# A change to a kernel

A Trainium2 kernel in Tile. Each change is traced through the code before it is run; then its result is given, and at the end why.

## The inputs

From the reference program:

~~~python
D_MODEL = 1024
BATCH = 1
SEQ = 1024
DEPTH = 1
DEC_BATCH = 8
DEC_SEQ = 8
PAST_LEN = 4096
PAGE_SIZE = 128
HEAD_DIM = 64
ATTN_W = D_MODEL // 2
CONV_W = D_MODEL // 4
POOL_W = D_MODEL - ATTN_W - CONV_W
MIX_W = ATTN_W + CONV_W + POOL_W
N_Q_HEADS = ATTN_W // HEAD_DIM
N_KV_HEADS = 2
Q_PER_KV = N_Q_HEADS // N_KV_HEADS
KV_W = N_KV_HEADS * HEAD_DIM
N_BRANCH = 3
CONV_HEADS = CONV_W // HEAD_DIM
CONV_K = 3
CONV_BUF = CONV_K - 1
POOL_WINDOWS = (2, 4, 8, 16)
POOL_GROUPS = len(POOL_WINDOWS)
POOL_GW = POOL_W // POOL_GROUPS
POOL_BUF = max(POOL_WINDOWS) - 1
CMP_BLOCK = 32
CMP_STRIDE = 16
SLC_BLOCK = 64
N_SLC = 16
WINDOW = 512
SLC_QBLOCK = 64
WIN_QBLOCK = 128
FFN_HIDDEN = -(-(8 * D_MODEL) // (3 * 256)) * 256
IN_WIDTHS = (ATTN_W,) + (KV_W,) * 6 + (N_Q_HEADS * N_BRANCH,) + (CONV_W,) * 3 + (POOL_W,)
IN_W = sum(IN_WIDTHS)
IN_SPLITS = tuple(np.cumsum(IN_WIDTHS)[:-1].tolist())
EPS = 1e-6
NEG = -1e30
FORCE = 1e4
ATTN_SCALE = HEAD_DIM ** -0.5
~~~

The reference program's inputs, by name, type and shape:

~~~text
x_prompt: float32 [1, 1024, 1024]
x_sample: float32 [8, 8, 1024]
cache_nsa_kv: float32 [1, 320, 128, 4, 2, 64]
state_win_kv: float32 [1, 8, 512, 2, 2, 64]
state_conv: float32 [1, 8, 2, 256]
state_pool: float32 [1, 8, 15, 256]
page_table: int32 [8, 32]
c_prompt: float32 [1, 1024]
c_sample: float32 [8, 1024]
norm_mix: float32 [1, 1024]
norm_ffn: float32 [1, 1024]
w_ada: float32 [1, 1024, 6144]
b_ada: float32 [1, 6144]
w_in: float32 [1, 1024, 2328]
w_out: float32 [1, 1024, 1024]
q_norm: float32 [1, 64]
k_norm: float32 [1, 3, 64]
cmp_pe: float32 [1, 2, 32, 64]
cmp_w1: float32 [1, 2, 2048, 64]
cmp_w2: float32 [1, 2, 64, 64]
conv_w: float32 [1, 3, 256]
conv_bias: float32 [1, 256]
pool_w: float32 [1, 4, 64, 64]
pool_scale: float32 [1, 256]
w_up: float32 [1, 1024, 5632]
w_down: float32 [1, 2816, 1024]
~~~

## The kernel

This version passes the check below. Parts that the changes do not touch are left out, as marked.

~~~python
from contextlib import ExitStack
import concourse.bass as bass
import concourse.tile as tile
from concourse import mybir
from concourse._compat import with_exitstack
F32 = mybir.dt.float32
F32R = mybir.dt.float32r
BF16 = mybir.dt.bfloat16
I32 = mybir.dt.int32
AF = mybir.ActivationFunctionType
OP = mybir.AluOpType
AX = mybir.AxisListType
PSUM = bass.MemoryType.PSUM
DRAM = bass.MemoryType.DRAM
P = 128
D = 1024
KT = D // P
SEQ = 1024
# ... lines 19 to 23 left out
HALF = 272
# ... lines 25 to 57 left out
class Kernel:
# ... lines 59 to 72 left out
    def run(self, *tasks):
        for prio, gen in tasks:
            self.spawn(prio, gen)
        while self.tasks:
            now = self.t["pe"]
            task = min((x for x in self.tasks if x[1] + MARGIN <= now), key=lambda x: x[0](), default=None)
            if task is None:
                task = min(self.tasks, key=lambda x: x[1])
                self.t["pe"] = max(now, task[1])
            try:
                task[1] = next(task[2]) or 0.0
            except StopIteration:
                self.tasks.remove(task)
# ... lines 86 to 93 left out
    def take(self, tag):
        f = self.free[tag]
        f.remove(min(f))
        return self.bank(tag)
# ... lines 98 to 129 left out
    def evac(self, out, in_, n, ready=None):
        r = self.t["pe"] if ready is None else ready
        if max(self.t["act"], r) + 0.06 + n * 0.00083 <= max(self.t["dve"], r) + 0.07 + n * 0.00104:
            self.nc.scalar.activation(out, in_, AF.Copy)
# ... lines 134 to 142 left out
    def split(self, hi, lo, src, n, ready=0.0, eng="dve"):
        self.last_hi = self.nc.scalar.activation(hi, src, AF.Copy)
        r = self.use("act", 0.09 + n * 0.00084, ready)
        return self.combine(lo, src, hi.bitcast(F32), OP.subtract, n, r, eng)
    def bank(self, tag="b"):
        return self.ps.tile([P, 512], F32, name="bank", tag=tag, bufs=self.tags[tag])
# ... lines 149 to 157 left out
    def constants(self):
# ... lines 159 to 167 left out
        nc.sync.dma_start(self.pt, i["ptab"])
        self.load = load
        ident = c.tile([P, P], F32, name="ident")
        nc.gpsimd.memset(ident, 0.0)
        nc.gpsimd.affine_select(out=ident, in_=ident, compare_op=OP.not_equal, fill=1.0, base=0,
                                pattern=[[-1, P]], channel_multiplier=1)
        self.ident = ident
        self.mean_d = c.tile([P, P], F32, name="mean_d")
        nc.vector.memset(self.mean_d, 1.0 / D)
        self.mean_h = c.tile([P, P], F32, name="mean_h")
        nc.vector.memset(self.mean_h, 0.0)
        nc.vector.memset(self.mean_h[0:64, 0:64], 1.0 / 64)
        nc.vector.memset(self.mean_h[64:128, 64:128], 1.0 / 64)
        self.eps = c.tile([P, 1], F32, name="eps")
        nc.vector.memset(self.eps, EPS)
        self.kgain = load("kgain", [P, 3])
        self.pe = load("peT", [P, 2, KT, 2])
        self.w2 = load("w2", [P, 64])
    def constants2(self):
        nc, c, load = self.nc, self.c, self.load
        self.bada = load("bada", [P, 6, KT])
        self.norm1 = load("norm1", [P, KT])
# ... lines 190 to 206 stand in the diff
            for k, wd in enumerate((2, 4, 8, 16)):
                h = slice(64 * (k % 2), 64 * (k % 2) + 64)
                nc.vector.tensor_scalar(pm[h, k // 2], pc[h], float(wd), None, op0=OP.min)
            nc.vector.reciprocal(self.pcnt, pm)
    def masks(self, c):
        nc = self.nc
        with self.pool("ctmp") as tp:
            z = tp.tile([P, P], F32, name="z")
            nc.gpsimd.memset(z, 0.0)
            def mask(out, n, pattern, base, cm, op):
                m = tp.tile([P, P], F32, name="m", bufs=3)
                nc.gpsimd.affine_select(out=m[:, :n], in_=z[:, :n], compare_op=op, fill=NEG, base=base,
                                        pattern=pattern, channel_multiplier=cm)
                nc.vector.tensor_copy(out, m[:, :n])
            self.m_slc = c.tile([P, SEQ], BF16, name="m_slc")
            nc.gpsimd.memset(self.m_slc, 0.0)
            mask(self.m_slc[:, SEQ - P:], P, [[-1, P]], 0, 1, OP.is_ge)
            self.m_edge = c.tile([P, 5 * P], BF16, name="m_edge")
            nc.gpsimd.memset(self.m_edge, 0.0)
            mask(self.m_edge[:, :P], P, [[1, P]], 0, -1, OP.is_gt)
            nc.vector.tensor_copy(self.m_edge[:, 4 * P:], self.m_slc[:, SEQ - P:])
            self.m_cmp = c.tile([P, 63], BF16, name="m_cmp")
# ... lines 229 to 234 left out
    def constants3(self, c):
        nc = self.nc
        tp = c
        ti = tp.tile([P, 1], I32, name="ti")
        nc.gpsimd.iota(ti, pattern=[[0, 1]], base=0, channel_multiplier=1)
        t7 = tp.tile([P, 1], I32, name="t7")
        nc.vector.tensor_scalar(t7, ti, 7, None, op0=OP.bitwise_and)
        tv = tp.tile([P, 1], F32, name="tv")
        nc.vector.tensor_copy(tv, t7)
        di = tp.tile([P, P], I32, name="di")
        nc.gpsimd.iota(di, pattern=[[1, P]], base=P, channel_multiplier=-1)
        d7 = tp.tile([P, P], I32, name="d7")
        nc.vector.tensor_scalar(d7, di, 7, None, op0=OP.bitwise_and)
        eq = tp.tile([P, P], F32, name="eq")
# ... lines 249 to 254 left out
        a = tp.tile([P, 4, 64], F32, name="a")
# ... lines 256 to 258 left out
        ge = tp.tile([P, 4, 64], F32, name="ge")
        nc.vector.tensor_scalar(ge, a, 0.0, None, op0=OP.is_ge)
        ok = tp.tile([P, 4, 64], F32, name="ok")
# ... lines 262 to 264 left out
        w = tp.tile([P, 8], F32, name="w")
# ... lines 266 to 270 left out
        si = tp.tile([P, 4, 2, 8, 8], F32, name="si")
# ... lines 272 to 276 left out
        hi = tp.tile([P, 8], F32, name="hi")
        for b2 in range(2):
            nc.gpsimd.iota(hi[64 * b2:64 * b2 + 64], pattern=[[-8, 8]], base=0, channel_multiplier=1,
                           allow_small_or_imprecise_dtypes=True)
        hg = tp.tile([P, 8], F32, name="hg")
        nc.vector.tensor_scalar(hg, hi, 0.0, None, op0=OP.is_ge)
        self.hind = c.tile([P, 8], F32, name="hind")
        nc.vector.scalar_tensor_tensor(self.hind, hi, 7.0, hg, op0=OP.is_le, op1=OP.mult)
    def square_sum(self, pool, ss, x, k, n, ready, width=384, eng="dve"):
        nc = self.nc
        sq = ss if k == 0 else pool.tile([P, width], F32, name="n_t", bufs=3)
        nc.scalar.activation(sq[:, :n], x, AF.Square)
        r = self.use("act", 0.09 + n * 0.00084, ready, table="silu")
        if k:
            r = self.combine(ss[:, :n], ss[:, :n], sq[:, :n], OP.add, n, r, eng)
        return r + 0.1
    def ordered(self, eng, f):
        with self.tc.issue_after(self.order[eng].ins) if eng in self.order else ExitStack():
            self.order[eng] = f()
        return self.order[eng]
    def front(self, h, np_, ap, tp):
        nc, i = self.nc, self.i
        self.order = {}
        A = lambda *a, **k: self.ordered("act", lambda: nc.scalar.activation(*a, **k))
        V = lambda name, *a, **k: self.ordered("dve", lambda: getattr(nc.vector, name)(*a, **k))
        M = lambda *a: self.ordered("pe", lambda: self.mm(*a))
        X = lambda dst, src: self.ordered("sp", lambda: nc.sync.dma_start(dst, src))
        ct = ap.tile([P, KT, 32], F32, name="ct")
        nc.scalar.dma_start(ct, i["cT"])
        self.sc = self.c.tile([P, KT, 32], F32, name="sc")
# ... lines 307 to 313 stand in the diff
        work = lambda: np_.tile([P, 384], F32, name="n_t", bufs=2)
        size = [384, 384, SEQ - CHUNKS[2][0]]
        def x_load(c):
            c0, n = CHUNKS[c]
            X(x[c], i["xT"][:, :, c0:c0 + n])
        def ada_load(y):
            wada[y] = []
            for g in range(4):
                t = ap.tile([P, 2, 256], F32, name="wada", bufs=12)
                X(t, i["wada"][(4 if y < 4 else 0) + g, :, y % 4 * 2:y % 4 * 2 + 2, :])
                wada[y].append(t)
        def token_load(y):
            raw.append(self.stream_tile().rearrange("p a b -> p (a b)")[:, 0:1120].rearrange("p (k m) -> p k m", k=4))
            X(raw[y], i["wtok"][:, y * 4:y * 4 + 4])
        def ada(y, acc):
            for k in range(2):
                for g in range(4):
                    M(acc[32 * g:32 * g + 32, 0:256], self.sc[:, y % 4 * 2 + k, :], wada[y][g][:, k, :],
                      y % 4 + k == 0, y % 4 + k == 4)
            del wada[y]
        def ada_rows(acc):
            t = ap.tile([P, 256], F32, name="ada_s")
            A(t, acc[:, 0:256], AF.Copy)
            return t
        def ada_turn(t, r):
            tr = self.bank()
            for j in range(2):
                self.ordered("pe", lambda: self.tr(tr[:, j * P:(j + 1) * P], t[:, j * P:(j + 1) * P]))
            for j in range(2):
                V("tensor_tensor", self.mod[:, r].rearrange("p (g j) b -> p j g b", j=2)[:, j],
                  tr[:, j * P:(j + 1) * P].rearrange("p (g m) -> p g m", m=32)[:, :, 0:9],
                  self.bada[:, r].rearrange("p (g j) -> p j g", j=2)[:, j][:, :, None].to_broadcast([P, 4, 9]), op=OP.add)
        def square(c, k):
            n = CHUNKS[c][1]
            t = ss if k == 0 else work()[:, :n]
            A(t[:, :n], x[c][:, k, :n], AF.Square)
            if k:
                V("tensor_tensor", ss[:, :n], ss[:, :n], t, op=OP.add)
        def hi(c, k):
            A(h[c][0][:, k, :size[c]], x[c][:, k, :size[c]], AF.Copy)
        def lo(c, k):
            V("tensor_tensor", h[c][1][:, k, :size[c]], x[c][:, k, :size[c]], h[c][0][:, k, :size[c]].bitcast(F32),
              op=OP.subtract)
        def starts(c):
            return 0, P, CHUNKS[c][1] - P
        def sums(c):
            m = self.bank()
            for q, a in enumerate(starts(c)):
                M(m[:, q:q + 1], ss[:, a:a + P], self.mean_d[:, 0:1], True, True)
            A(rt[c], m[:, 0:3], AF.Sqrt, bias=self.eps[:, 0:1])
            V("reciprocal", rt[c], rt[c])
            b = self.pair384(1)
            V("tensor_copy", b.rearrange("p (q m) -> p q m", q=3), rt[c][:, :, None].to_broadcast([P, 3, P]))
            return b
        def spread(c, b):
            n = CHUNKS[c][1]
            m = self.bank()
            for q, a in enumerate(starts(c)):
                z = slice(starts(c)[q - 1] + P - a if q else 0, P)
                M(m[:, a + z.start:a + P], b[z, q * P:q * P + P], self.ident[z, z], True, True)
            rs[c] = self.pair384(2 + c % 2)
            A(rs[c][:, :n], m[:, :n], AF.Copy)
        def scaled(c, k):
            n = size[c]
            V("scalar_tensor_tensor", x[c][:, k, :n], x[c][:, k, :n], s[:, k, 0:1], rs[c][:, :n], op0=OP.mult, op1=OP.mult)
        def hi2(c, k):
            A(h[c][0][:, k, :size[c]], x[c][:, k, :size[c]], AF.Identity, bias=sh[:, k, 0:1])
        def lo2(c, k):
            V("scalar_tensor_tensor", h[c][1][:, k, :size[c]], x[c][:, k, :size[c]], sh[:, k, 0:1],
              h[c][0][:, k, :size[c]].bitcast(F32), op0=OP.add, op1=OP.subtract)
        w = [tp.tile([P, KT, 280], F32R, name="wt_" + z) for z in ("hi", "lo")]
        def token(j, ks=range(KT), acc=None):
            acc = self.bank() if acc is None else acc
            c, a = j // 3, j % 3 * P
            for k in ks:
                for u, v in ((0, 0), (0, 1), (1, 0)):
                    M(acc[:, :280], h[c][u][:, k, a:a + P], w[v][:, k], k == u == v == 0, k == KT - 1 and u == 1)
            return acc
# ... lines 392 to 398 stand in the diff
        x_load(0)
        for y in range(3):
            ada_load(y)
        ss = self.pair384(0)
        for k in range(KT):
            square(0, k)
            hi(0, k)
            lo(0, k)
        acc = self.bank()
        ada(0, acc)
        ada_load(3)
        token_load(0)
        token_load(1)
        x_load(1)
        ada(1, acc)
        x_load(2)
        ada_load(4)
        ada(2, acc)
        b = sums(0)
        ada(3, acc)
        t = ada_rows(acc)
# ... lines 420 to 493 stand in the diff
        for d, a, n in ((self.vt, 0, 256), (self.gates, 256, 24)):
# ... lines 495 to 504 stand in the diff
        self.table = "sigmoid"
    def compress_setup(self, pool):
        nc = self.nc
        self.w1 = self.stream_tile()
        w1 = self.w1.rearrange("p a (b m) -> p (a b) m", m=P)
        self.w1 = w1
        with self.tc.issue_after(self.order["sp"].ins):
            nc.sync.dma_start(w1, self.i["w1"].rearrange("p v k m -> p (v k) m"))
            for x in range(2):
                self.compress_load(x)
        yield self.use("dma", 2.9, self.t["pe"]) + 2.5
        acc = yield from self.bank_of("b")
        with self.tc.issue_after(self.tok_last.ins):
            for kv in range(2):
                for k in range(KT):
                    self.mm(acc[:, 2 * kv:2 * kv + 2], w1[:, kv * KT + k, :], self.pe[:, kv, k, :], k == 0, k == KT - 1)
        pa = pool.tile([P, 4], F32, name="pe_a")
        nc.vector.tensor_copy(pa, acc[:, 0:4])
        self.give("b", self.use("dve", 0.1, self.t["pe"]))
        self.pec = self.c.tile([P, 1], F32, name="pec")
        pv = pool.tile([P, 1], F32, name="pe_v")
# ... lines 526 to 582 left out
    def compress_evac(self, uv, vt, pre, half, n=16):
# ... lines 584 to 586 left out
        for g in range(2):
            vg = vt.rearrange("p g (n c) -> p g n c", c=8)[:, g, dst]
            nc.scalar.activation(vg[0:64], src[64:128, 0, g], AF.Copy)
            nc.scalar.activation(vg[64:128], src[0:64, 1, g], AF.Copy)
# ... lines 591 to 599 left out
        raw = self.stream_tile()
# ... lines 601 to 619 left out
    def compress_post(self, pool, b, vt, pre, r, w=256):
# ... lines 621 to 642 left out
        nc.scalar.activation(ko, o[0][:, 0:w], AF.Copy)
# ... lines 644 to 671 left out
    def weights(self, pool, srcs, bufs=2, raw_bufs=2, lo_eng="dve"):
# ... lines 673 to 681 left out
        def split():
            i = st["s"]
            if i < len(srcs):
# ... lines 685 to 687 left out
                hi = pool.tile([P, D], F32R, name="w_hi", bufs=bufs)
                lo = pool.tile([P, D], F32R, name="w_lo", bufs=bufs)
                r = self.split(hi, lo, t, D, at, lo_eng)
                v = lambda a: a.rearrange("p (k m) -> p k m", m=P)
                st["hl"][i] = (v(hi), v(lo), r)
# ... lines 693 to 700 left out
    def project(self, w, h, ch, n, acc=None, ks=range(KT)):
        acc = self.bank() if acc is None else acc
# ... lines 703 to 706 left out
    def head_norm(self, pool, out, acc, n, gain, tag="b", done=None):
# ... lines 708 to 724 left out
    def conv_steps(self, pool, j):
# ... lines 726 to 732 left out
        r = lambda a, np_, n: a[:, np_:n].rearrange("p (b t) -> p b t", t=NT)
        def cg(ch, acc):
            c0, n = CHUNKS[ch]
            cgs[ch] = pool.tile([P, 384], F32, name="cgs", bufs=3)
            nc.scalar.activation(cgs[ch][:, :n], acc, AF.Copy)
            self.use("act", 0.09 + n * 0.00084, self.t["pe"])
        def ch_(ch, acc):
            c0, n = CHUNKS[ch]
            np_ = min(n, SEQ - c0)
            nc.vector.tensor_tensor(u[:, 2 + c0:2 + c0 + np_], acc[:, :np_], cgs[ch][:, :np_], op=OP.mult)
            y = ys[ch] = pool.tile([P, 384], F32, name="cy", bufs=3)
            parts = [(y[:, :np_], lambda k: u[:, c0 + k:c0 + k + np_])]
            if np_ < n:
                nc.vector.tensor_tensor(us[:, :, 2:], r(acc, np_, n), r(cgs[ch], np_, n), op=OP.mult)
                parts.append((r(y, np_, n), lambda k: us[:, :, k:k + NT]))
# ... lines 748 to 761 left out
    def pooling_steps(self, pool, j):
# ... lines 763 to 774 left out
        def step(ch, acc):
            c0, n = CHUNKS[ch]
            np_ = min(n, SEQ - c0)
            nc.scalar.activation(e[:, 15 + c0:15 + c0 + np_], acc[:, :np_], AF.Copy)
            if np_ < n:
                nc.scalar.activation(es[:, :, 15:], acc[:, np_:n].rearrange("p (b t) -> p b t", t=NT), AF.Copy)
# ... lines 781 to 783 left out
        def finish(r):
# ... lines 785 to 788 left out
            def double(dst, src, sh, rows):
                nc.vector.tensor_tensor(dst[rows, sh:], src[rows, sh:], src[rows, :E - sh], op=OP.add)
                nc.vector.tensor_copy(dst[rows, :sh], src[rows, :sh])
# ... lines 792 to 801 left out
            for g, sg in enumerate((s, s2)):
# ... lines 803 to 805 left out
                nc.vector.tensor_tensor(f[r_], sg[r_, 15:31], self.pcnt[r_, j], op=OP.mult)
                nc.vector.tensor_tensor(f[r_], f[r_], e[r_, 15:31], op=OP.subtract)
                nc.vector.scalar_tensor_tensor(e[r_, 15:], sg[r_, 15:], iw, e[r_, 15:], op0=OP.mult, op1=OP.subtract)
                nc.vector.tensor_copy(e[r_, 15:31], f[r_])
            yield self.use("dve", 4.0) + 0.3
            for c0, n in CHUNKS:
                m = self.bank()
                np_ = min(n, SEQ - c0)
                self.mm(m[:, :np_], pw, e[:, 15 + c0:15 + c0 + np_], True, True)
                if np_ < n:
                    self.mm(m[:, np_:n], pw, es[:, :, 15:], True, True)
                y = pool.tile([P, 384], F32, name="py")
                nc.scalar.activation(y[:, :n], m[:, :n], AF.Copy, scale=self.poolsc[:, j:j + 1])
                self.use("act", 0.22 + n * 0.001, self.t["pe"])
                nc.scalar.dma_start(self.mix_d[:, 6 + j, c0:c0 + n], y[:, :n])
            self.pooled += 1
        return step
    def input_projection(self, h):
        nc = self.nc
        zp_ = self.pool("zout", "left")
        zp = zp_.__enter__()
        self.vt = zp.tile([P, 9, 256], F32, name="vt_")
# ... lines 828 to 838 stand in the diff
        yield from self.hold(lambda: self.ahead)
        hn_, hn, pp_ = self.ahead
        zq_ = self.pool("zq", "left")
        self.q = zq_.__enter__().tile([P, 4, T], F32, name="q")
        self.zout = (zq_, zp_)
        order = ["kc", "vc", "cg0", "ch0", "bg0", "cg1", "ch1", "bg1", "p0", "ks", "p1", "kw", "q0", "q1", "q2", "q3"]
        self.ada2 = self.pool("ada2", "left")
        self.ada_pool = self.ada2.__enter__()
        with self.pool("z", "left") as z:
            load, split, get = self.weights(z, [self.i["win"][ORDER.index(n)] for n in order], raw_bufs=2, bufs=2)
            def tiles(names, step):
                for nm in names:
                    w = get()
                    load()
                    for ch, (c0, n) in enumerate(CHUNKS):
                        yield max(w[2], max(self.h_at[ch]))
                        if nm in PINNED:
                            heads = self.heads
                            acc = self.project(w, h, ch, n, None, range(KT // 2))
                            yield from self.hold(lambda: self.heads > heads)
                            with self.tc.issue_after(self.last_mean.ins):
                                self.project(w, h, ch, n, acc, range(KT // 2, KT))
# ... lines 861 to 866 left out
            def kcv(nm, ch, acc, c0, n):
                self.evac(self.kcv[:, nm == "vc", c0:c0 + n], acc, n)
            def qk(nm, ch, acc, c0, n):
                if nm[0] == "q":
                    out, gain, done = self.q[:, int(nm[1]), c0:c0 + n], self.qgain[:, 0:1], None
                else:
                    j = int(nm == "kw")
                    out, gain = self.ksw[:, j, c0:c0 + n], self.kgain[:, 1 + j:2 + j]
                    done = lambda: nc.gpsimd.dma_start(self.o["kskwT"][:, j, c0:c0 + n], out)
                self.spawn(0, self.head_norm(hn, out, acc, n, gain, done=done))
            load()
            load()
            split()
            self.spawn(0.5, self.late_ada())
            yield from tiles(["kc", "vc"], kcv)
            yield from self.hold(lambda: self.formed == 1)
            pp_.__exit__(None, None, None)
            nc.gpsimd.dma_start(self.o["kcvcT"], self.kcv)
            z0 = self.z_steps
            self.spawn(lambda: 0.9 if self.octets <= PACE * (self.z_steps - z0) else 1.5, self.compress_more())
            with self.pool("conv") as cv:
                for j in range(2):
# ... lines 889 to 894 stand in the diff
                    step = self.pooling_steps(pl, j)
                    yield from tiles(["p" + str(j)], lambda nm, ch, acc, c0, n: step(ch, acc))
                    yield from tiles(names, qk)
                    yield from self.hold(lambda: self.pooled > j)
            with self.pool("pre") as pp:
                self.spawn(0.6, self.more_ahead(pp))
                yield from tiles(["q0", "q1", "q2", "q3"], qk)
                yield from self.hold(lambda: self.formed == 3)
            yield from self.hold(lambda: self.prompt_at and self.heads == 18 and 5 in self.ada_at)
            hn_.__exit__(None, None, None)
        self.ada2.__exit__(None, None, None)
    def first_ahead(self):
        yield from self.hold(lambda: self.front_done)
        hn_, pp_ = self.pool("hn"), self.pool("pre")
        self.ahead = hn_, hn_.__enter__(), pp_
        yield from self.up_weights_ahead(pp_.__enter__(), 0)
    def more_ahead(self, pool):
        for j in range(1, AHEAD_W):
            yield from self.up_weights_ahead(pool, j)
    def up_weights_ahead(self, pool, j):
        nc = self.nc
        raw = pool.tile([P, 2, D], F32, name="p_raw")
# ... lines 917 to 935 left out
    def late_ada(self):
# ... lines 937 to 950 left out
        for i, (r, k) in enumerate(steps):
# ... lines 952 to 962 left out
            for h in range(2):
# ... lines 964 to 971 left out
                for j in range(2):
                    for x in range(2):
                        v = tr[:, j * P + 64 * x:j * P + 64 * x + 64].rearrange("p (q m) -> p q m", m=32)
                        nc.vector.tensor_tensor(mod[:, h, j, x], v[:, :, 0:9],
                                                bada[:, h, j, x][:, :, None].to_broadcast([P, 2, 9]), op=OP.add)
                self.give(tag, self.use("dve", 0.8, self.t["pe"]))
            if r == 4:
                nc.vector.scalar_tensor_tensor(self.s2, self.mod[:, 4], 1.0,
                                               self.norm2[:, :, None].to_broadcast([P, KT, 9]), op0=OP.add, op1=OP.mult)
# ... lines 981 to 990 left out
        self.acc = None
# ... lines 992 to 1002 left out
    def scores(self, pool, u, j, half, br):
# ... lines 1004 to 1009 left out
        if br == "slc":
            kj, off = 0, (0 if j < 7 else 64)
            seg = [(1, 64 - off, ns)] + ([(0, 0, nc_)] if j < 7 else [])
            lo, hi, mask, m0 = off, 64 + ns, self.m_slc, SEQ - ns - 64
        else:
            kj, off = 1, 64 + w0
            seg = [(2, 0, nw)] + ([(0, nw, nc_)] if j == 7 else [])
            lo, hi = 64 + w0, 64 + ns
            mask, m0 = (self.m_edge, -64 - w0) if j >= 4 else (self.m_slc, SEQ - ns - 64)
        cut = [lo, hi] if hi - lo <= 512 else [lo, lo + (hi - lo + 127) // 128 * 64, hi]
# ... lines 1020 to 1030 left out
        Pt = pool.tile([P, 4, SEQ], F32, name="P", bufs=2)
        ready = 0.0
        K = self.K[kj]
        for hl in range(2):
# ... lines 1035 to 1037 left out
            for x, (pieces, parts) in enumerate(banks):
# ... lines 1039 to 1045 left out
                for g in range(2):
                    t[g] = self.t["pe"] + 0.1
                    for (y, col, p0, n, mk) in parts:
                        z = x if y == 0 else 0
                        self.last_evac = nc.vector.tensor_tensor_reduce(out=Pt[:, 2 * g + hl, col:col + n], in0=S[g][:, p0:p0 + n], in1=mk,
                                                       scale=-1.0, scalar=3e38, op0=OP.add, op1=OP.min,
# ... lines 1052 to 1057 left out
            for y, (b, col, n) in enumerate(seg):
                sy = st[:, :, y]
                for g in range(2):
                    Ps = Pt[:, 2 * g + hl, col:col + n]
                    nc.scalar.activation(Ps, Ps, AF.Exp, scale=-1.0, bias=sy[:, g, 0:1], accum_out=sy[:, g, 1:2])
                    ta = self.use("act", 0.14 + n * 0.00042, t[g] + 0.1, table="exp")
                nc.vector.reciprocal(sy[:, :, 2:3], sy[:, :, 1:2])
                if b == 0 and j == 0:
                    nc.vector.tensor_tensor(sy[:, :, 2:3], sy[:, :, 2:3], self.rowok[:, :, None].to_broadcast([P, 2, 1]), op=OP.mult)
                gate = self.gates[:, j].rearrange("p (g c) -> p g c", g=2)[:, :, 3 * r + b:3 * r + b + 1]
# ... lines 1068 to 1078 left out
    def values(self, pool, u, j, half, br, Pt, seg, ready):
# ... lines 1080 to 1094 left out
        A = self.acc
        q = []
        last = tiles[-1][0]
        def pv():
            pt, _, some = q.pop(0)
            self.together([lambda x=x, n=n, v=v, col=col, g=g: self.mm(
                A[64 * g:64 * g + 64, 0:256], v[g], pt[:n, x, 2 * g:2 * g + 2],
# ... lines 1102 to 1133 left out
        if br == "win":
            o = pool.tile([P, 2, P], F32, name="mo", bufs=2)
            nc.scalar.activation(o, A[:, 0:256].rearrange("p (r q) -> p r q", r=2), AF.Copy)
# ... lines 1137 to 1153 left out
    def sample_select(self, pool, p, st):
        nc = self.nc
        part = pool.tile([P, 12, P], F32, name="part", bufs=2)
        nm = pool.tile([P, 12], F32, name="nm", bufs=2)
        den = pool.tile([P, 12], F32, name="den", bufs=2)
        st.update(part=part, nm=nm, den=den)
# ... lines 1160 to 1179 left out
        for j, x in enumerate((8, 10)):
            nc.vector.tensor_tensor_reduce(out=sn[:, j], in0=S2[:, 64 * j:64 * j + 64], in1=self.m_new[:, p],
                                           scale=-1.0, scalar=3e38, op0=OP.add, op1=OP.min, accum_out=nm[:, x:x + 1])
        for j, x in enumerate((8, 10)):
            nc.scalar.activation(sn[:, j], sn[:, j], AF.Exp, scale=-1.0, bias=nm[:, x:x + 1], accum_out=den[:, x:x + 1])
# ... lines 1185 to 1195 left out
        self.mm(g[:, 0:24], self.sel[:, p], self.gates[:, 8], True, True)
# ... lines 1197 to 1201 left out
        nc.vector.tensor_tensor(ga, g[:, 0:24].rearrange("p (h b) -> p b h", b=3),
                                self.hind[:, None, :].to_broadcast([P, 3, 8]), op=OP.mult)
# ... lines 1204 to 1223 left out
        nc.scalar.activation(ct[:, 0:2], tr[:, 0:256].rearrange("p (h c) -> p h c", h=2), AF.Copy)
        nc.scalar.activation(ct[64:128, 2:4], tr[0:64, 256:512].rearrange("p (h c) -> p h c", h=2), AF.Copy)
# ... lines 1226 to 1234 left out
        nc.scalar.activation(part[:, 11], o[:, 0:P], AF.Copy)
# ... lines 1236 to 1241 left out
        nc.vector.tensor_copy(part[:, 8:11:2], o[:, 0:256].rearrange("p (h c) -> p h c", h=2))
# ... lines 1243 to 1267 left out
    def sample_attention(self, pool):
# ... lines 1269 to 1276 left out
        for u in range(36):
# ... lines 1278 to 1292 left out
            if x < 8:
                i1 = st["bias"][:, 8 * x:8 * x + 8][:, :, None].to_broadcast([P, 8, 64])
                nc.vector.tensor_tensor_reduce(out=v(e), in0=v(S[:, 0:512]), in1=i1, scale=-1.0, scalar=3e38,
                                               op0=OP.add, op1=OP.min, accum_out=st["nm"][:, nx:nx + 1])
            else:
                nc.vector.tensor_tensor_reduce(out=e, in0=S[:, 0:512], in1=self.m_win, scale=-1.0, scalar=3e38,
# ... lines 1299 to 1301 left out
            nc.scalar.activation(e, e, AF.Exp, scale=-1.0, bias=st["nm"][:, nx:nx + 1],
# ... lines 1303 to 1306 left out
    def sample_values(self, pool, u, st, kv, e, nx, ready, src):
# ... lines 1308 to 1320 left out
        self.give("a", self.evac(st["part"][:, nx], o[:, 0:P], P))
# ... lines 1322 to 1327 left out
    def sample_combine(self, pool, st, p):
        nc = self.nc
        nm, den, part, gr = st["nm"], st["den"], st["part"], st["gr"]
# ... lines 1331 to 1336 left out
        for x, (a, b) in enumerate(br):
            nc.scalar.activation(w[:, a:b], nm[:, a:b], AF.Exp, scale=-1.0, bias=ds_[:, x:x + 1])
# ... lines 1339 to 1346 left out
        nc.vector.tensor_scalar(o, part[:, 11], gr[:, 0:1], None, op0=OP.mult)
        for c in range(11) if p < 3 else (8, 10, 0, 1, 2, 3, 4, 5, 6, 7, 9):
            nc.vector.scalar_tensor_tensor(o, part[:, c], w[:, c:c + 1], o, op0=OP.mult, op1=OP.add)
# ... lines 1350 to 1397 left out
    def residual(self, out, acc, m, c0, n, gate, x, pool):
        nc = self.nc
        np_ = min(n, SEQ - c0)
        nc.vector.scalar_tensor_tensor(out[:, :np_], acc[:, :np_], gate[:, m, 0:1], x[:, :np_], op0=OP.mult, op1=OP.add)
        if np_ < n:
            r = lambda a: a[:, np_:n].rearrange("p (b t) -> p b t", t=NT)
            tmp = pool.tile([P, NB, NT], F32, name="r_t", bufs=2)
            nc.vector.tensor_tensor(tmp, r(acc), gate[:, m, 1:9][:, :, None].to_broadcast([P, NB, NT]), op=OP.mult)
            nc.vector.tensor_tensor(r(out), r(x), tmp, op=OP.add)
        return self.use("dve", 0.13 + np_ * 0.00104 + (0.27 if np_ < n else 0), self.t["pe"] + 0.1)
# ... lines 1408 to 1417 left out
    def piece(self, pool, src, ready, eng="dve", names=("w_hi", "w_lo"), bufs=9):
        hi = pool.tile([P, 512], F32R, name=names[0], bufs=bufs)
        lo = pool.tile([P, 512], F32R, name=names[1], bufs=bufs)
        v = (lambda a: a) if len(src.shape) == 2 else self.halves
        r = self.split(v(hi), v(lo), src, 512, ready, eng)
        return hi, lo, r
# ... lines 1424 to 1427 left out
    def output_projection(self, wp, pool, nt, x1, opened):
# ... lines 1429 to 1434 left out
        raw, ws, mx, parts = [], [], self.mix0, {}
# ... lines 1436 to 1452 left out
        def mix(n=1):
            for _ in range(n):
                c, k0, t, at = mx.pop(0)
                with self.tc.issue_after(self.w_hi.ins) if c else ExitStack():
                    for k in range(2):
                        hi = pool.tile([P, HALF], F32R, name="mh", bufs=17)
                        lo = pool.tile([P, HALF], F32R, name="ml", bufs=17)
                        r = self.split(hi, lo, t[:, k], HALF, at)
                        parts[c, k0 + k] = (hi, lo, r)
# ... lines 1462 to 1478 left out
        for cs in groups:
            ss = {c: nt.tile([P, HALF], F32, name="n_ss", bufs=2) for c in cs}
            for m in range(KT):
                w = ws.pop(0)
                load()
                for c in cs:
                    yield max(w[0][2], parts[c, 0][2])
                    acc = self.bank()
# ... lines 1487 to 1494 left out
                    if c == 0 and m == 2:
                        with self.tc.issue_after(done.ins):
                            self.sample_store(3, self.bank(), self.co, self.smo)
# ... lines 1498 to 1509 left out
    def late_norm(self, nt, ch, x1, ss, ready):
        nc = self.nc
        c0, n = QUARTERS[ch]
        np_ = min(n, SEQ - c0)
# ... lines 1514 to 1516 left out
        self.mm(m[:, :n], self.mean_d, ss, True, True)
# ... lines 1518 to 1523 left out
        s, sh = self.s2, self.mod[:, 3]
        for x in range(KT):
# ... lines 1526 to 1529 left out
            if np_ < n:
                v = t[:, np_:n].rearrange("p (b t) -> p b t", t=NT)
                nc.vector.tensor_tensor(v, v, s[:, k, 1:9][:, :, None].to_broadcast([P, NB, NT]), op=OP.mult)
                nc.vector.tensor_tensor(v, v, sh[:, k, 1:9][:, :, None].to_broadcast([P, NB, NT]), op=OP.add)
                r = self.use("dve", 0.3)
            nc.scalar.activation(t[:, :np_], t[:, :np_], AF.Identity, scale=s[:, k, 0:1], bias=sh[:, k, 0:1])
# ... lines 1536 to 1539 left out
    def operands(self, pool, nt, p, i, x1, H):
        if p:
            hi, lo = [pool.tile([P, 7, HALF], F32R, name=f"b_{x}{i}") for x in ("hi", "lo")]
            hi, lo = [[a[:, y] for y in range(7)] for a in (hi, lo)]
        else:
            if i == 0:
                self.first = [[pool.tile([P, 4, HALF], F32R, name=f"b_{x}{y}") for x in ("hi", "lo")] for y in range(7)]
            hi, lo = [[self.first[y][x][:, i] for y in range(7)] for x in range(2)]
# ... lines 1548 to 1551 left out
        src = {4: (B21, B11, OP.subtract), 5: (B22,), 2: (B11,), 1: (B11, B22, OP.add), 3: (B12, B22, OP.subtract),
               7: (B21, B22, OP.add), 6: (B11, B12, OP.add)}
        H[p, i] = (hi, lo)
        for y, x in enumerate(PRODUCTS):
# ... lines 1556 to 1559 left out
            self.op_at[p] = self.split(hi[y], lo[y], t, HALF, r)
# ... lines 1561 to 1563 left out
    def up_operands(self, ra, rb):
        A11, A12 = ra[:, 0:512], ra[:, 512:1024]
        A21, A22 = rb[:, 0:512], rb[:, 512:1024]
        return {4: (A22,), 5: (A11, A12, OP.add), 2: (A21, A22, OP.add), 1: (A11, A22, OP.add), 3: (A11,),
                7: (A12, A22, OP.subtract), 6: (A21, A11, OP.subtract)}
# ... lines 1569 to 1589 left out
    def up(self, fp, j, p, W, H, step):
        nc = self.nc
        bank = {}
        g = self.pair(0 if (j, p) == (0, 1) else p + 2 * (j % 2 == 0))
        t1 = lambda name: fp.tile([P, HALF], F32, name=name, bufs=1)
        for y, x in enumerate(PRODUCTS):
            key = {4: "b", 5: "c", 2: "b", 1: "a", 3: "c", 7: "a", 6: "c"}[x]
            first = key not in bank
            yield max(W[y][2], self.op_at[p] if y == 0 else 0.0)
            if first:
                bank[key] = self.bank()
            acc = bank[key][:, :HALF]
# ... lines 1602 to 1605 left out
            b = bank["b"][:, :HALF]
            r = self.t["pe"]
            dve = lambda o, s, z, op: nc.vector.tensor_tensor(o, s, z, op=op)
            if x == 4:
                m4 = t1("f_m")
                nc.scalar.activation(m4, acc, AF.Copy)
                self.use("act", 0.32, r)
            elif x == 5:
                w5 = m4
                dve(w5, m4, acc, OP.subtract)
# ... lines 1616 to 1620 left out
            elif x == 3:
# ... lines 1622 to 1624 left out
                dve(v, v, b, OP.subtract)
# ... lines 1626 to 1641 left out
    def down_operands(self, pool, j, p, g, r):
# ... lines 1643 to 1648 left out
        def form(x, a, b):
            u, v = {5: ("A", 0), 6: ("A", 1), 7: ("C", 0), 4: ("C", 1)}[x]
# ... lines 1651 to 1653 left out
            self.combine(T[x], a, T[b] if isinstance(b, int) else b, OP.subtract, HALF, r, "pool")
# ... lines 1655 to 1667 left out
        self.forming += [lambda f=f, v=v: f(*v) for f, v in (
            (form, (5, B1[:, 1], B1[:, 0])), (form, (7, B2[:, 1], B1[:, 1])), (parts, (B1[:, 0:1], 0)),
            (form, (6, B2[:, 1], 5)), (form, (4, B2[:, 0], 6)), (parts, (B2, 1)), (parts, ("A", 3)), (parts, ("C", 5)))]
# ... lines 1671 to 1685 left out
        raw = {}
# ... lines 1687 to 1732 left out
    def down_plan(self):
# ... lines 1734 to 1736 left out
        raw, temp = {}, {}
# ... lines 1738 to 1748 left out
        def form(x, e):
# ... lines 1750 to 1757 left out
            for z in range(q):
# ... lines 1759 to 1761 left out
                else:
                    w = self.wts.tile([P, 512], F32, name="w_s", bufs=2)
                    at = self.combine(w, t[:, z], X[:, z], OP.subtract if x == 3 else OP.add, 512, r, "pool")
# ... lines 1765 to 1767 left out
                hi, lo = [pool.tile([P, 512], F32R, name=nm, bufs=bufs) for nm in names]
                if x == 7:
                    self.nc.scalar.activation(hi, w, AF.Copy, scale=-1.0)
                    at = self.use("act", 0.52, at)
                    self.nc.vector.scalar_tensor_tensor(lo, w, -1.0, hi.bitcast(F32), op0=OP.mult, op1=OP.subtract)
                    self.use("dve", 0.6, at)
                else:
                    self.split(hi, lo, w, 512, at)
                self.d_w[x, 2 * e + z] = hi, lo
# ... lines 1777 to 1779 left out
        def update(e):
            X = self.d_x[:, 2 * e:2 * e + groups[e][1]]
            t, r = raw["b", e]
            for z in range(groups[e][1]):
                self.combine(X[:, z], t[:, z], X[:, z], OP.subtract, 512, r, "pool")
# ... lines 1785 to 1830 left out
    def x1_back(self, c, h):
        n = min(HALF, SEQ - c * HALF)
        with self.tc.issue_after(self.g_load.ins):
            self.nc.sync.dma_start(self.x2[c][:, 4 * h:4 * h + 4, :n], self.x1_d[:, 4 * h:4 * h + 4, c * HALF:c * HALF + n])
# ... lines 1835 to 1837 left out
    def down_run(self, dp):
        nc = self.nc
        self.dp = dp
        x2 = self.x2 = {}
        self.d_x = dp.tile([P, 11, 512], F32, name="d_x")
        for c in range(4):
            x2[c] = dp.tile([P, KT, HALF], F32, name=f"x2{c}")
        xs = dp.tile([P, KT, NS], F32, name="x2s")
        n3 = SEQ - 3 * HALF
        bank = {}
        s = 0
        self.down_pump(s)
        def done(m, c):
            t = x2[c][:, m]
            if c == 3:
                v = t[:, n3:].rearrange("p (b t) -> p b t", t=NT)
                nc.vector.tensor_tensor(v, v, self.mod[:, 5, m, 1:9][:, :, None].to_broadcast([P, NB, NT]), op=OP.mult)
# ... lines 1855 to 1857 left out
        def out(x, p, i):
            m, c = {2: (i, 0), 1: (i, 0), 6: (i, 1), 7: (4 + i, 1), 4: (4 + i, 0), 5: (4 + i, 1), 3: (i, 1)}[x]
            c += 2 * p
            self.down_gate(x2[c][:, m], bank["xyyyyzz"[(2, 1, 6, 7, 4, 5, 3).index(x)], p][i][:, :HALF], m, c)
            if x in (1, 4, 5, 3):
                done(m, c)
        for f, (x, p) in enumerate(self.d_phases):
            key = "xyyyyzz"[(2, 1, 6, 7, 4, 5, 3).index(x)], p
            new = x in (2, 1, 5)
            if new:
                bank[key] = [self.bank() for _ in range(4)]
            last = f == len(self.d_phases) - 1
            def product(i, k):
                w, g = self.d_w[x, k], self.d_g[f, k]
                c = slice(P * i, P * i + P)
                self.mm3(bank[key][i][:, :HALF], (w[0][:, c], w[1][:, c]), g, new and k == 0, k == 10, not new)
# ... lines 1874 to 1880 left out
            for k in range(11):
# ... lines 1882 to 1885 left out
                if f == 1 and k == 5:
                    nc.gpsimd.memset(x2[3][:, :, n3:], 0.0)
# ... lines 1888 to 1964 left out
    def build(self):
# ... lines 1966 to 1975 left out
        self.raw = {}
# ... lines 1977 to 1981 left out
        self.constants()
        self.base = self.ctx.enter_context(self.pool("base", "left"))
        self.pairs = 0
        self.co = self.base.tile([P, P], F32, name="co3")
        self.smo = self.base.tile([P, 4, 2, NT], F32, name="smo3")
        st_ = self.pool("stream", "left")
        self.stream = st_.__enter__()
        cp_ = self.pool("cmp", "left")
        self.cp = cp = cp_.__enter__()
        kp_ = self.pool("kv")
        kp = kp_.__enter__()
        self.kv = kp.tile([P, 4, T], F32, name="kv_")
        self.ksw, self.kcv = self.kv[:, 0:2], self.kv[:, 2:4]
        self.kcp = kp.tile([P, 64], F32, name="kcp")
        hp_ = self.pool("h")
        hp = hp_.__enter__()
        h = [(hp.tile([P, KT, n], F32R, name=f"h_hi{c}"), hp.tile([P, KT, n], F32R, name=f"h_lo{c}"))
             for c, (_, n) in enumerate(CHUNKS)]
        self.mix_d = self.dram.tile([P, 8, T], F32, name="mix_d")
        self.w_d = self.dram.tile([AHEAD_W, P, 7, 2, 512], F32, name="w_d")
        self.formed = 0
        self.w1 = None
# ... lines 2004 to 2010 stand in the diff
        self.psum_phase("ps_s", {"S": 6, "a": 2})
        self.cmp_tags = ("S", "a")
        with self.pool("att", "left") as ap:
            self.K = [[ap.tile([P, 64 + SEQ], F32R, name=f"k{x}{j}") for x in "hl"] for j in range(2)]
            with ExitStack() as opened:
                self.run((0, self.attention(ap, kp_, opened)), (3, self.sample(opened, cp, range(EARLY, NB))))
        for p in self.zout:
            p.__exit__(None, None, None)
        cp_.__exit__(None, None, None)
        st_.__exit__(None, None, None)
        self.psum_phase("ps_f", {"b": 8})
        self.x1_d = self.dram.tile([P, KT, T], F32, name="x1_d")
        self.g_d = self.dram.tile([P, 2, 7, NH // 2, 2, HALF], F32, name="g_d")
        self.g_r = self.dram.tile([P, 2, 7, 2, HALF], F32, name="g_r")
        self.hidden = {}
        self.gs = None
        self.forming = []
        self.stores = []
        self.steps = 0
        self.run((1, self.tail()))
        self.ps_ctx.__exit__(None, None, None)
# ... lines 2032 to 2034 left out
def layout(inp):
# ... lines 2036 to 2049 left out
    d["qgain"] = c(np.tile(f["q_norm"][0], 2)[:, None])
# ... lines 2051 to 2055 left out
    gates = w[:, 1280:1304]
# ... lines 2057 to 2063 left out
    d["wtok"] = feat(np.concatenate([vs, vw, gates], 1))
# ... lines 2065 to 2086 left out
    raw = pool[:, :, 0:2].reshape(NPOOL, 8, 8, 2, 2, 2, 64)
    raw = raw.transpose(0, 3, 6, 4, 2, 5, 1).reshape(NPOOL, P, 256)
# ... lines 2089 to 2143 left out
~~~

## The check

Each version is built for the chip and then run in the instruction-level simulator with its race detector on. The run must end, and the outputs must be finite and agree with the reference within bounds. A version can fail by a data race, a semaphore race, a deadlock, NaN or inf, wrong values, a read of memory that it has not written, or a refusal by the build. The simulator fills memory that was never written with NaN and refuses most reads of bytes that still belong to an earlier tile. Tile gives a tile its slot at its first write; tiles of one tag take their slots in the order in which the code first writes them, while other ready work may be reordered; a deadlock over slots is found when the kernel is built.

## Change 1, to the kernel above

~~~diff
--- before.py
+++ after.py
@@ -190,17 +190,17 @@
         self.norm2 = load("norm2", [P, KT])
         qg = load("qgain", [P, 1])
         self.qgain = c.tile([P, 1], F32, name="qgain_s")
-        nc.vector.tensor_scalar(self.qgain, qg, 0.125, None, op0=OP.mult)
+        self.qgain_raw = qg
         self.convw = load("convw", [P, 2, 3])
         self.convb = load("convb", [P, 2])
         self.poolsc = load("poolsc", [P, 2])
         self.mod = c.tile([P, 6, KT, 9], F32, name="mod")
+        self.pcnt = c.tile([P, 2, 16], F32, name="pcnt")
         self.s1 = c.tile([P, KT, 9], F32, name="s1")
         self.s2 = c.tile([P, KT, 9], F32, name="s2")
     def pool_counts(self):
         nc, c = self.nc, self.c
         with self.pool("ctmp") as tp:
-            self.pcnt = c.tile([P, 2, 16], F32, name="pcnt")
             pc = tp.tile([P, 16], F32, name="pc")
             nc.gpsimd.iota(pc, pattern=[[1, 16]], base=1, channel_multiplier=0, allow_small_or_imprecise_dtypes=True)
             pm = tp.tile([P, 2, 16], F32, name="pm")
@@ -307,7 +307,7 @@
         A(self.sc, ct, AF.Silu)
         x = [np_.tile([P, KT, 384], F32, name="x0"),
              self.kv.rearrange("p v t -> p (v t)")[:, 0:KT * 384].rearrange("p (k t) -> p k t", k=KT),
-             np_.tile([P, KT, 320], F32, name="x2")]
+             tp.tile([P, KT, 320], F32, name="x2")]
         rt = [np_.tile([P, 3], F32, name=f"n_rt{c}") for c in range(3)]
         s, sh = self.s1, self.mod[:, 0]
         wada, raw, rs = {}, [], {}
@@ -392,7 +392,7 @@
         def out(j, acc):
             r = rt[j // 3][:, j % 3:j % 3 + 1]
             A(self.vt[:, j, 0:256], acc[:, 0:256], AF.Copy, scale=r)
-            V("tensor_scalar", self.gates[:, j, :], acc[:, 256:280], r, None, op0=OP.mult)
+            A(self.gates[:, j, :], acc[:, 256:280], AF.Copy, scale=r)
         def run(f, c, ks):
             for k in ks:
                 f(c, k)
@@ -420,74 +420,79 @@
         ada_turn(t, 1)
         V("scalar_tensor_tensor", s, self.mod[:, 1], 1.0, self.norm1[:, :, None].to_broadcast([P, KT, 9]),
           op0=OP.add, op1=OP.mult)
-        spread(0, b)
         ada_load(5)
         ada_load(6)
         for k in range(KT):
             A(w[0][:, k], raw[k // 4][:, k % 4], AF.Copy, scale=s[:, k, 0:1])
             V("scalar_tensor_tensor", w[1][:, k], raw[k // 4][:, k % 4], s[:, k, 0:1], w[0][:, k].bitcast(F32),
               op0=OP.mult, op1=OP.subtract)
-        out(0, token(0))
-        run(hi, 1, range(5))
+        spread(0, b)
+        t0 = token(0)
+        run(hi, 1, range(4))
         run(lo, 1, range(4))
+        out(0, t0)
+        run(hi, 1, range(4, 8))
+        run(lo, 1, range(4, 8))
+        run(scaled, 0, range(8))
         out(1, token(1))
-        run(hi, 1, range(5, 8))
-        run(lo, 1, range(4, 8))
         ss = self.pair384(0)
-        run(square, 1, range(2))
-        out(2, token(2))
-        run(square, 1, range(2, 8))
-        b = sums(1)
+        run(square, 1, range(4))
+        t2 = token(2)
+        out(2, t2)
+        run(square, 1, range(4, 8))
         acc = self.bank()
         ada(4, acc)
         ada_load(7)
         t3 = token(3)
-        run(scaled, 0, range(8))
+        b = sums(1)
+        run(hi, 2, range(4))
+        run(lo, 2, range(8))
+        ada(5, acc)
         spread(1, b)
         out(3, t3)
-        run(hi, 2, range(8))
-        run(lo, 2, range(8))
-        ada(5, acc)
+        run(hi, 2, range(4, 8))
         ada(6, acc)
         out(4, token(4))
         ss = self.pair384(0)
-        run(square, 2, range(8))
+        run(square, 2, range(4))
         ada(7, acc)
         t = ada_rows(acc)
         t5 = token(5, range(4))
         ada_turn(t, 0)
+        run(square, 2, range(4, 8))
         token(5, range(4, 8), t5)
         self.tok_last = self.order["pe"]
         out(5, t5)
         b = sums(2)
         run(hi2, 0, range(8))
-        run(lo2, 0, range(8))
+        run(lo2, 0, range(4))
         spread(2, b)
         t6 = token(6)
         v = x[2][:, :, SEQ - CHUNKS[2][0]:]
         r3 = lambda a: a.rearrange("p k (b t) -> p k b t", t=NT)
         bc = lambda a: a[:, :, 1:9][:, :, :, None].to_broadcast([P, KT, NB, NT])
+        sb = work()[:, 0:32 * KT].rearrange("p (k m) -> p k m", m=32)
+        V("tensor_copy", sb, sh[:, :, 0:1].to_broadcast([P, KT, 32]))
         V("tensor_tensor", v, v, rs[2][:, None, 256:320].to_broadcast([P, KT, NS]), op=OP.mult)
         V("tensor_tensor", r3(v), r3(v), bc(s), op=OP.mult)
         V("tensor_tensor", r3(v), r3(v), bc(sh), op=OP.add)
-        sb = work()[:, 0:32 * KT].rearrange("p (k m) -> p k m", m=32)
-        V("tensor_copy", sb, sh[:, :, 0:1].to_broadcast([P, KT, 32]))
+        run(lo2, 0, range(4, 8))
         out(6, t6)
+        m = self.bank()
+        for y in range(2):
+            for g in range(4):
+                M(m[32 * g:32 * g + 32, 0:280], sb[:, 4 * y + g], raw[y][:, g], y == 0, y == 1)
+        t7 = token(7)
+        part = work()[:, 0:280]
+        A(part, m[:, 0:280], AF.Copy)
         acc = self.bank()
         for k in range(KT):
             M(acc[64:128, 0:280], v[:, k], raw[k // 4][:, k % 4], k == 0, k == KT - 1)
         m = self.bank()
-        for y in range(2):
-            for g in range(4):
-                M(m[32 * g:32 * g + 32, 0:280], sb[:, 4 * y + g], raw[y][:, g], y == 0, y == 1)
-        V("memset", self.gates[0:64, 8], 0.0)
-        V("tensor_copy", self.gates[64:128, 8], acc[64:128, 256:280])
+        M(m[:, 0:280], self.mean_d, part, True, True)
+        out(7, t7)
+        A(self.gates[64:128, 8], acc[64:128, 256:280], AF.Copy)
         A(self.vt[64:128, 8, 0:256], acc[64:128, 0:256], AF.Copy)
-        part = work()[:, 0:280]
-        A(part, m[:, 0:280], AF.Copy)
-        out(7, token(7))
-        m = self.bank()
-        M(m[:, 0:280], self.mean_d, part, True, True)
         run(scaled, 1, range(8))
         run(hi2, 1, range(8))
         run(lo2, 1, range(8))
@@ -495,10 +500,10 @@
             V("scalar_tensor_tensor", d[:, 0:8], m[:, None, a:a + n].to_broadcast([P, 8, n]), float(D // 32), d[:, 0:8],
               op0=OP.mult, op1=OP.add)
         run(scaled, 2, range(8))
+        A(h[2][0][:, :, 256:320], v, AF.Copy)
+        V("tensor_tensor", h[2][1][:, :, 256:320], v, h[2][0][:, :, 256:320].bitcast(F32), op=OP.subtract)
         run(hi2, 2, range(8))
         run(lo2, 2, range(8))
-        A(h[2][0][:, :, 256:320], v, AF.Copy)
-        V("tensor_tensor", h[2][1][:, :, 256:320], v, h[2][0][:, :, 256:320].bitcast(F32), op=OP.subtract)
         nc.gpsimd.dma_start(self.o["vtok"][0:8].rearrange("j p f -> p j f"), self.vt[:, 0:8])
         nc.gpsimd.dma_start(self.o["vtok"][8, 64:128], self.vt[64:128, 8])
         A(self.gates, self.gates, AF.Sigmoid)
@@ -828,11 +833,13 @@
         self.gates = zp.tile([P, 9, 24], F32, name="gates")
         self.vcp = zp.tile([64, P], F32, name="vcp")
         self.spawn(0.6, self.first_ahead())
+        nc.gpsimd.memset(self.gates[0:64, 8], 0.0)
         with self.pool("tok", "left") as tp:
             with self.pool("norm") as np_:
                 with self.pool("ada") as ap:
                     self.front(h, np_, ap, tp)
         self.front_done = True
+        nc.vector.tensor_scalar(self.qgain, self.qgain_raw, 0.125, None, op0=OP.mult)
         self.t.update(pe=56.0, act=58.0, dve=64.0, pool=50.0, dma=45.0)
         self.h_at = [[50.0] * KT, [60.0] * KT, [66.0] * KT]
         yield 0.0
@@ -889,6 +896,7 @@
                     st = dict(zip(("cg", "ch", "bg"), self.conv_steps(cv, j)))
                     yield from tiles([n + str(j) for n in ("cg", "ch", "bg")],
                                      lambda nm, ch, acc, c0, n: st[nm[:2]](ch, acc))
+            self.pool_counts()
             with self.pool("pooling") as pl:
                 self.pooled = 0
                 for j, names in ((0, ["ks"]), (1, ["kw"])):
@@ -2004,7 +2012,6 @@
         self.post_free = True
         self.selected = 0
         self.constants2()
-        self.pool_counts()
         early = lambda: 0.9 if self.octets * 30 < EARLY * 4 * self.z_steps else 2
         self.run((1, self.input_projection(h)), (early, self.compress(cp, range(EARLY), 1)))
         hp_.__exit__(None, None, None)
~~~

### Trace

1. Hunks in order.
 - constants2: the `self.qgain` scaling on VectorE goes; `qg` is kept as `self.qgain_raw`. `self.pcnt` [P,2,16] is allocated here instead of in `pool_counts`.
 - front: `x[2]` [P,8,320] F32 (10,240 bytes per partition) moves from pool `np_` to pool `tp`.
 - `out`: the 24 gate columns go through ScalarE Copy with `scale=r`.
 - front body: `spread`, `token`, `hi`, `lo`, `square`, `scaled`, `sums`, `ada`, `out` and the sample matmuls are reordered. Touched: bank tag, `pair384` 0 to 3, `n_t` (2 buffers), `wada` (12 buffers), `h[c]`, `x[c]`.
 - the end of front: the split of columns 256:320 of `h[2]` moves ahead of `hi2`/`lo2`.
 - input_projection: a GpSimd memset of `gates[0:64, 8]` before front, the qgain scaling after it, and `pool_counts()` between the conv and pooling pools.
 - build: the `pool_counts()` call goes.

2. qgain. The write `nc.vector.tensor_scalar(self.qgain, self.qgain_raw, 0.125, ...)` is traced after front. Its printed reader is `qk`, which passes `self.qgain[:, 0:1]` for q0 to q3, traced later in the same generator. `qg` comes from the same `load` as `self.norm2`, which is also read long afterwards. Write precedes read.

3. pcnt. `nc.vector.reciprocal(self.pcnt, pm)` now runs after the conv pool closes and before `pooling` opens. The reader is `self.pcnt[r_, j]` in `finish`, inside `pooling`. `pool_counts` contains no yield in its printed lines, so its `ctmp` pool opens and closes with no other task between. Closed by `self.pool_counts()` standing above `with self.pool("pooling")`.

4. `x[2]` in `tp`. `ap`, `np_` and `tp` close together after front, and no printed read of `x[2]` comes after front. The move changes the side of SBUF by 10,240 bytes; the totals of either side cannot be formed from the printed lines.

5. Gates. ScalarE may read PSUM, and `A(self.vt[:, j, 0:256], ..., scale=r)` already has the same operand form, a per-partition scale from `rt`. The Trainium skill's ScalarE page gives scale as an immediate or a per-partition pointer. Row 8: the memset covers partitions 0 to 63, the ScalarE copy 64 to 127, then `A(self.gates, self.gates, AF.Sigmoid)` reads all nine rows. The memset targets SBUF, so GpSimd is legal. Every byte is written.

6. `pair384`. Slot 0: `ss` for chunk 0 is read by `sums(0)` before the second `ss` is written; that one is read by `sums(1)` before the third. Slot 1: `b` of `sums(0)` is read by `spread(0, b)` before `sums(1)` writes. Slot 2: `rs[0]` is read by `run(scaled, 0, range(8))`, now before token 1, and `rs[2]` is written at `spread(2, b)`. Is any reader emitted after the next writer? None is.

7. `wada`. Loads 4, 5 and 6 hold 12 tiles. `ada_load(7)` follows `ada(4, acc)`, which frees four. `n_t`: `sb` takes the slot of square k=6 and `part` that of k=7, both read by VectorE adds emitted earlier. No slot wait points forward.

8. Banks. t0 is live across `hi`/`lo` of chunk 1. The ada accumulator is live from `ada(4)` to `ada_rows`; beside it stand t3, the bank of `sums(1)` and that of `spread(1)`, later that of `token(4)`. At the end t7, `acc` and `m` are live. About four at once; the bank count itself is not printed here. Emission order is a valid execution order at that count, so the engine chains form no cycle unless the count is below that.

9. Chunk 0 and chunk 1 splits. `hi(1)` 0..3 then `lo(1)` 0..3, then `hi(1)` 4..7 then `lo(1)` 4..7, all before token 3. `scaled(0)` overwrites `x[0]` after `hi(0)`, `lo(0)` and `square(0)`, and all of `square(0)` feeds `sums(0)` beforehand. `lo2(0)` is cut at k=4, and `hi2(0)` covers 0..7 before both parts. `hi2(0)` overwrites `h[0][0]` after tokens 0, 1 and 2. These hold.

10. Chunk 2. The new lines are `run(hi, 2, range(4))`, `run(lo, 2, range(8))`, then `ada(5, acc)`, `spread(1, b)`, `out(3, t3)`, and only then `run(hi, 2, range(4, 8))`. Does `lo` need `hi` of the same k? `lo` subtracts `h[c][0][:, k, :size[c]].bitcast(F32)` from `x[c][:, k]`.
 - k=0: `hi` wrote `h[2][0][:, 0, :256]`; fine. k=3: written; fine.
 - k=4: `lo(2, 4)` reads `h[2][0][:, 4, 0:256]`. The only writers of those bytes in front are `hi(2, 4)`, `hi2(2, 4)`, both emitted later.
 - k=7: the same.
 `run` is `for k in ks: f(c, k)`, so nothing shifts the order.

11. Could scheduling repair it? Dependencies follow the traced order: the later `hi(2, 4)` becomes a write after read and must wait for `lo(2, 4)`. The chain of `ordered("act", ...)` also keeps it behind `out(3, t3)`. The read before the write is therefore certain on every schedule, and it is no race, since the pair is ordered.

12. Were the bytes written earlier by another route? `h_hi2` is a tile of pool `h`, allocated once in `build`; no printed line before front writes it. So the four slabs of 256 columns are unwritten and hold the simulator's NaN fill. The result goes into `h[2][1][:, 4:8]`, which `token(6)` and `token(7)` read through `(0, 1), (1, 0)` pairs of `h[c][u]` with u=1. `lo2(2)` overwrites it only afterwards. The low parts then reach `self.vt` rows 6 and 7, hence `vtok`.

13. Remaining places. The sample split reads `v` after its last `bc(sh)` add, and columns 256:320 are disjoint from `size[2]` = 256 in `hi2`/`lo2`. `m` from `mean_d` is read by the VectorE loop after `out(7, t7)`; that bank is not reused between.

14. Weighing. The moves of qgain, pcnt, gates and banks close as far as the printed lines go. The read by `lo(2, 4..7)` of never-written `h[2][0]` is certain and precedes any NaN it spreads to the output. The forecast is a failure by reading unwritten memory, with NaN in `vtok` as its consequence.

Verdict before the run: it reads memory that it has not written, or goes out of bounds (chance of passing: 3 in 100).

### Result

The version read memory that it had not written, or went out of bounds.

~~~text
RuntimeError: Attempt to read data for sbuf tensor h_hi2_107 (id: 22) accessed memory that's uninitialized
~~~

## Trying a fix

Steps 10 to 12 already found this. The tensor `h_hi2_107` of the message is `h[2][0]`, tile `h_hi2`: `run(lo, 2, range(8))` reads its k=4 to 7 before `run(hi, 2, range(4, 8))`. A repair must put each `hi` first; cutting `lo` at k=4 keeps the new ScalarE order.

~~~diff
--- before.py
+++ after.py
@@ -447,9 +447,10 @@
         b = sums(1)
         run(hi, 2, range(4))
-        run(lo, 2, range(8))
+        run(lo, 2, range(4))
         ada(5, acc)
         spread(1, b)
         out(3, t3)
         run(hi, 2, range(4, 8))
+        run(lo, 2, range(4, 8))
         ada(6, acc)
         out(4, token(4))
~~~

Each `lo(2, k)` now follows its `hi(2, k)`, and all eight low slabs are written before `token(6)` reads them. The later half still reads `x[2]` before `scaled` changes it, and takes no new tile or bank. The build already passed with the moved `x[2]`, so space should hold. What remains is a fault the first one hid, such as in the sample rows or in `pool_counts` at its new place; the traced orders there look sound. Chance of passing: 88 in 100.

The patched version passed the check.

The run confirms that the message came from the `lo` range alone and that nothing hidden behind it fails the check; the patched version was not run on a chip. The patch cures the fault. It gives up only having all eight `lo` before `ada(5, acc)`, and keeps the rest of the change. Other printed splits need no mending. The other hunks passed only together, so none is proven alone.

## Why change 1 failed

The deciding rule is that a read takes what earlier traced writes left. A first writer traced later becomes a write after read, which Tile holds behind the read. The rule comes from the check's stated conditions and Tile's dependency order, the positions from the code. Before the change, a full `run(hi, 2, range(8))` stood ahead of the full `lo` run.

On a chip (not run) `lo` would be x minus stale bytes, and `token(6)` and `token(7)` would add it to the true `hi`. By the code these rows would be wrong unless the stale bytes happened to equal `hi`; even zeros would count x about twice. So the harm is real.

The trace in hindsight. Steps 10 and 11 decided it, and the forecast named the right kind of failure.

Step 12 is false in "through `(0, 1), (1, 0)` pairs of `h[c][u]` with u=1": the loop has u = 1 only for (1, 0); (0, 1) reads `h[c][0]`. The finding does not depend on it. Its NaN path to `vtok` was not reached, since the run stopped at the read.

The recounts of 10,240 bytes, 12 `wada` tiles, the `n_t` slots and 256 columns hold. Step 2 rests on the left-out `load`, step 4 on unprinted pool totals and step 8 on an unprinted bank count; the patched version keeps these parts unchanged, so the check accepts them.

To carry over. When a reorder cuts a producer loop over k into parts, match the range of each consumer loop against the parts emitted before it.
